# A change to a kernel

A Trainium2 kernel in raw Bass. Each change is traced through the code before it is run; then its result is given, and at the end why.

## The inputs

From the reference program:

~~~python
D_MODEL = 1024
BATCH = 1
SEQ = 256
DEPTH = 2
N_MEM = 256
D_MIX = D_MODEL
HGRN_DK = 128
HGRN_DV = 128
HGRN_WIDTH = D_MIX // 2
HGRN_HEADS = HGRN_WIDTH // HGRN_DV
HGRN_KW = HGRN_HEADS * HGRN_DK
FOX_DH = 64
FOX_WIDTH = D_MIX - HGRN_WIDTH
FOX_HEADS = FOX_WIDTH // FOX_DH
CHUNK = 64
Q_BLOCK = 128
D_FF = 2816
CROSS_HEADS = 4
CROSS_DH = D_MODEL // CROSS_HEADS
EPS = 1e-6
N_IN = 2 * HGRN_KW + 2 * HGRN_WIDTH + 3 * FOX_WIDTH + FOX_HEADS
HEAD_DIM = 64
ROPE_THETA = 500000.0
ROT_DIMS = HEAD_DIM // 4
NORM_EPS = 1e-6
MASK_BIG = 1e30
NSA_HEADS = 8
NSA_KV_GROUPS = 2
NSA_HPG = NSA_HEADS // NSA_KV_GROUPS
CMP_LEN = 32
CMP_STRIDE = 16
CMP_HIDDEN = 2 * HEAD_DIM
SEL_LEN = 64
SEL_TOPN = 16
SEL_LOCAL = 2
WIN_LEN = 512
DIL_HEADS = 8
DIL_PAIRS = ((128, 1), (512, 4), (2048, 16))
MLA_HEADS = 16
MLA_Q_RANK = 256
MLA_KV_RANK = 128
MLA_NOPE = 64
MLA_ROPE = 32
MLA_V = 64
NSA_Q_W = NSA_HEADS * HEAD_DIM
NSA_KV_W = NSA_KV_GROUPS * HEAD_DIM
NSA_GATE_W = 3 * NSA_HEADS
def setup_inputs(seed=0):
    out = dict(first_inputs(seed))
    for name, value in second_inputs(seed + 1).items():
        if name != "x":
            out[name + "_2"] = value
    return out
def setup_inputs(seed=0):
    import zlib
    import numpy as np
    out = dict(_drawn_inputs(seed))
    spreads = {}
    factors = {'cross_norm': 7.37,
     'mem_norm': 4.362,
     'ffn1_norm_2': 4.638,
     'ffn2_norm_2': 5.34,
     'mix_norm_2': 5.552,
     'nsa_cmp_pos_k_2': 8.0,
     'mla_q_norm_2': 8.0,
     'mla_kv_norm_2': 8.0,
     'final_norm_2': 8.08,
     'nsa_cmp_pos_v_2': 2.952}
    for name, (base, spread) in spreads.items():
        noise = np.random.default_rng([zlib.crc32(name.encode()), seed]).standard_normal(out[name].shape)
        drawn = base * np.exp(spread * noise) if base else spread * noise
        out[name] = jnp.asarray(drawn.astype(out[name].dtype))
    for name, factor in factors.items():
        out[name] = (out[name] * factor).astype(out[name].dtype)
    return out
~~~

## The kernel

This version passes the check below. Parts that the changes do not touch are left out, as marked.

~~~python
import numpy as np
import concourse.bass as bass
from concourse import mybir
F32 = mybir.dt.float32
F32R = mybir.dt.float32r
ALU = mybir.AluOpType
ACTF = mybir.ActivationFunctionType
AX = mybir.AxisListType
P = 128
D = 1024
S = 256
NT = S // P
KT = D // P
# ... lines 14 to 19 left out
HEADS_F, DH_F = 8, 64
CH = 16
BL = 64
# ... lines 23 to 34 left out
SLOT = KT * 512
ACC, GU = (0, 1, 2, 3), ((4, 5), (6, 7))
def shape_constants():
# ... lines 38 to 41 left out
    count = np.zeros((S, S), int)
# ... lines 43 to 77 left out
class Signal:
    counting = True
    def __init__(self, nc, name, by=1):
        self.sem, self.by = nc.alloc_semaphore(name), by
        self.value, self.raised = {}, 0
    def __getitem__(self, key):
        return self.sem, self.value.get(key, 0) if Signal.counting else self.value[key]
    def tick(self, key):
        self.raised += self.by
        if Signal.counting:
            assert key not in self.value, key
            self.value[key] = self.raised
        assert self.value[key] == self.raised, key
        return self.sem, self.by
# ... lines 92 to 105 left out
def carve(arena, limit):
    at = [0]
# ... lines 108 to 116 left out
    take.at = at
    return take
def program(nc, a, c, out):
    def sb(name, shape):
        return nc.alloc_sbuf_tensor(name, shape, F32)
    psum = nc.alloc_psum_tensor("psum", [P, 8, 512], F32)
# ... lines 123 to 126 left out
    ident = sb("ident", [P, P])
# ... lines 128 to 134 left out
    ARENA = 26 * 1024 + 256
# ... lines 136 to 142 left out
    arena, arena_r = place("arena", [P, ARENA])
    hT, heads_hi = place("heads_hi", [P, KT, S])
    final_gain, heads_lo = place("heads_lo", [P, KT, S])
    hat, hat_r = place("hat", [P, NT, D])
    gate, _ = place("gate", [P, 2, S])
    hidden, _ = place("hidden", [P, 2, S])
    _, piece_room = place("piece_room", [P, 3, KT * P], back=NT * D + 4 * S)
    ring, ring_r = place("ring", [P, 2, SLOT])
# ... lines 151 to 158 left out
    def signal(name, by=1):
        signals.append(Signal(nc, name, by))
        return signals[-1]
    x_in, mem_in, setup_in = signal("x_in", 16), signal("mem_in", 16), signal("setup_in", 16)
    mix_in, wide_in, stored = signal("mix_in", 16), signal("wide_in", 16), signal("stored", 16)
    ring_in = [signal(f"ring_in{s}", 16) for s in range(2)]
    gu_in = [signal(f"gu_in{s}", 16) for s in range(2)]
    dn_in = [signal(f"dn_in{s}", 16) for s in range(2)]
    x_new, squared, mean_square, rms, hat_done = (signal(n) for n in ("x_new", "squared", "mean_square", "rms", "hat_done"))
    turned, h_hi, h_lo, h_act, h_dve = (signal(n) for n in ("turned", "h_hi", "h_lo", "h_act", "h_dve"))
    gu_hi, gu_lo, dn_hi, dn_lo = (signal(n) for n in ("gu_hi", "gu_lo", "dn_hi", "dn_lo"))
    gu_done, gu_cross, gu_sum, dn_done = signal("gu_done"), signal("gu_cross"), signal("gu_sum"), signal("dn_done")
    gated, combined, hid_hi_done, hid_lo_done = (signal(n) for n in ("gated", "combined", "hid_hi", "hid_lo"))
    product, product_out = signal("product"), signal("product_out")
    mem_ready, mem_turned, mem_T = signal("mem_ready"), signal("mem_turned"), signal("mem_T")
    setup_pe, setup_act, setup_dve, setup_pool = (signal(f"setup_{n}") for n in ("pe", "act", "dve", "pool"))
    gates_act, gates_dve, keys_done, zeroed, head_rms = (signal(n) for n in ("gates_act", "gates_dve", "keys_done", "zeroed", "head_rms"))
    spread, spread_relu, spread_exp, spread_q, spread_sum = (signal(n) for n in ("spread", "spread_relu", "spread_exp", "spread_q", "spread_sum"))
    picked, diag_sum, diag_done = (signal(n) for n in ("picked", "diag_sum", "diag_done"))
    lin_scored, lin_added, lin_summed, lin_out = (signal(n) for n in ("lin_scored", "lin_added", "lin_summed", "lin_out"))
    oh_act, oh_done, fox_z, fox_u, fox_c = (signal(n) for n in ("oh_act", "oh_done", "fox_z", "fox_u", "fox_c"))
    scored, masked, biased, exped, summed, gate_in, scaled = (signal(n) for n in ("scored", "masked", "biased", "exped", "summed", "gate_in", "scaled"))
    prob_turned, prob_T, weighed = signal("prob_turned"), signal("prob_T"), signal("weighed")
# ... lines 182 to 187 stand in the diff
    even_pe, even_pos, even_gate, even_sig, even_hid = (signal(f"even_{n}") for n in ("pe", "pos", "gate", "sig", "hid"))
    even_kv, even_pc, even_exp = (signal(f"even_{n}") for n in ("kv", "pc", "exp"))
    mla_pe, kr_in = signal("mla_pe"), signal("kr_in")
    latent_sq, latent_mean, latent_rms, latent_hat, latent_act, latent_dve = (signal(f"latent_{n}") for n in ("sq", "mean", "rms", "hat", "act", "dve"))
    turn, cycle, emptied_by = [0], [8], [None] * 8
    def bank(PE, emptied, b=None):
        if b is None:
            b = turn[0] % cycle[0]
            turn[0] += 1
        if emptied_by[b]:
            PE.wait_ge(*emptied_by[b])
        emptied_by[b] = emptied
        return b
    FFN_NORM = (0, 3, 4, 7, 9, 11, 12, 14)
    MIX_NORM = lambda l: 4 * l + 1
    CROSS_NORM = lambda l: 4 * l + 2
    END1, EVEN_NORM, MLA_NORM, END2 = 8, 10, 13, 15
    gain_of = {}
    for l in range(DEPTH):
        for n, g in ((4 * l, 0), (4 * l + 1, 1), (4 * l + 2, 2), (4 * l + 3, 4)):
            gain_of[n] = lambda k, g=g, l=l: gains[:, g, l, k:k + 1]
        for n, g in ((FFN_NORM[4 + 2 * l], 5), ((EVEN_NORM, MLA_NORM)[l], 6), (FFN_NORM[5 + 2 * l], 7)):
            gain_of[n] = lambda k, g=g, l=l: gains[:, g, l, k:k + 1]
    ffn_w = [tuple(a[f"ffn{n}_w_{part}"][l] for part in ("gate", "up", "down")) for l in range(DEPTH) for n in (1, 2)]
    ffn_w += [tuple(a[f"ffn{n}_w_{part}_2"][l] for part in ("gate", "up", "down")) for l in range(DEPTH) for n in (1, 2)]
    def act_square(ACT, n, i, half):
        ACT.wait_ge(*(x_in["x"] if n == 0 else x_new[n, i, half]))
        if i > 0:
            ACT.wait_ge(*squared[n, i - 1, half])
        ACT.activation(squares_junk[half], x[:, i, half * 512:(half + 1) * 512], ACTF.Square, scale=float(D) ** -0.5,
                       accum_out=stat[:, 2 * i + half:2 * i + half + 1]).then_inc(*squared.tick((n, i, half)))
# ... lines 219 to 221 left out
    def dve_norm(DVE, n, i):
        r = stat[:, 4 + i:5 + i]
        DVE.wait_ge(*squared[n, i, 1])
# ... lines 225 to 227 left out
        DVE.tensor_scalar(hat[:, i, :], x[:, i, :], r, None, ALU.mult).then_inc(*hat_done.tick((n, i)))
    def pool_norm(POOL, n):
        for i in range(NT):
            r = stat[:, 4 + i:5 + i]
            POOL.wait_ge(*mean_square[n, i])
            POOL.tensor_tensor(r, r, power[:, 0:1], ALU.pow).then_inc(*rms.tick((n, i)))
    def pe_turn(PE, n, emptied):
        for k0 in range(0, KT, 4):
            PE.wait_ge(*hat_done[n, 0])
            banks = [bank(PE, emptied(k)) for k in range(k0, k0 + 4)]
            for k, b in zip(range(k0, k0 + 4), banks):
                PE.transpose(psum[:, b, 0:P], hat[:, 0, k * P:(k + 1) * P], ident[:, :])
            PE.wait_ge(*hat_done[n, 1])
            for k, b in zip(range(k0, k0 + 4), banks):
                PE.transpose(psum[:, b, P:S], hat[:, 1, k * P:(k + 1) * P], ident[:, :]).then_inc(*turned.tick((n, k)))
            turned_at.update({(n, k): b for k, b in zip(range(k0, k0 + 4), banks)})
    turned_at, product_at, misc_at, out_at, heads_at, score_at = {}, {}, {}, {}, {}, {}
    prob_at, mem_at, rot_at, diag_at, lin_at = {}, {}, {}, {}, {}
    def act_parts(ACT, n, hi):
        for k in range(KT):
            ACT.wait_ge(*turned[n, k])
            ACT.activation(hi[:, k, :], psum[:, turned_at[n, k], 0:S], ACTF.Copy,
                           scale=gain_of[n](k)).then_inc(*h_hi.tick((n, k)))
    def dve_parts(DVE, n, hi, lo):
        for k in range(KT):
            DVE.wait_ge(*h_hi[n, k])
            DVE.scalar_tensor_tensor(lo[:, k, :], psum[:, turned_at[n, k], 0:S], gain_of[n](k), hi[:, k, :].bitcast(F32),
                                     ALU.mult, ALU.subtract).then_inc(*h_lo.tick((n, k)))
    def act_plain(ACT, n):
        for k in range(0, KT, 2):
            ACT.wait_ge(*turned[n, k])
            ACT.activation(hT[:, k, :], psum[:, turned_at[n, k], 0:S], ACTF.Copy,
                           scale=gain_of[n](k)).then_inc(*h_act.tick((n, k)))
    def dve_plain(DVE, n):
        for k in range(1, KT, 2):
            DVE.wait_ge(*turned[n, k])
            DVE.tensor_scalar(hT[:, k, :], psum[:, turned_at[n, k], 0:S], gain_of[n](k), None,
                              ALU.mult).then_inc(*h_dve.tick((n, k)))
    def plain_done(n, k):
        return (h_act if k % 2 == 0 else h_dve)[n, k]
# ... lines 268 to 272 left out
    def weights(name, k, n, of=None):
        return (of or ring)[:, slot_of[name], 0:k * n].rearrange("p (k n) -> p k n", k=k)
    def sp_load(SP, name, src, emptied=None):
        if emptied:
            SP.wait_ge(*emptied)
        SP.dma_start(weights(name, src.shape[1], src.shape[2]), src).then_inc(*ring_in[slot_of[name]].tick(name))
    def loaded(name):
        return ring_in[slot_of[name]][name]
    take = carve(arena_r, ARENA)
# ... lines 282 to 286 left out
    take = carve(arena, ARENA)
# ... lines 288 to 311 left out
    def sp_ffn(SP, f, before_end=None):
# ... lines 313 to 321 left out
    def act_gu_hi(ACT, f, b, j):
        s = b % 2
        ACT.wait_ge(*gu_in[s][f, b, 1])
        ACT.activation(gu_hi_t[:, s, j, :], flat(gu_w[:, s, j, :, :]), ACTF.Copy).then_inc(*gu_hi.tick((f, b, j)))
    def dve_gu_lo(DVE, f, b, j):
        s = b % 2
        DVE.wait_ge(*gu_hi[f, b, j])
        DVE.tensor_tensor(gu_lo_t[:, s, j, :], flat(gu_w[:, s, j, :, :]), gu_hi_t[:, s, j, :].bitcast(F32),
                          ALU.subtract).then_inc(*gu_lo.tick((f, b, j)))
    def act_dn_hi(ACT, f, b):
        s = b % 2
        ACT.wait_ge(*dn_in[s][f, b])
        ACT.activation(dn_hi_t[:, s, :], dn_w[:, s, :], ACTF.Copy).then_inc(*dn_hi.tick((f, b)))
    def dve_dn_lo(DVE, f, b):
        s = b % 2
        DVE.wait_ge(*dn_hi[f, b])
        DVE.tensor_tensor(dn_lo_t[:, s, :], dn_w[:, s, :], dn_hi_t[:, s, :].bitcast(F32),
                          ALU.subtract).then_inc(*dn_lo.tick((f, b)))
# ... lines 340 to 349 left out
    def pe_ffn(PE, f):
# ... lines 351 to 353 left out
        for b in range(FB):
            s = b % 2
            for j in range(2):
                g = bank(PE, gu_sum[f, b], GU[s][j])
                PE.wait_ge(*(gu_hi if b == 0 else gu_lo)[f, b, j])
                for k in range(KT):
                    if b == 0 and j == 0:
                        PE.wait_ge(*h_lo[n, k])
# ... lines 362 to 390 left out
    def act_ffn(ACT, f):
# ... lines 392 to 396 left out
        for b in range(FB):
            s = b % 2
            ACT.wait_ge(*gu_done[f, b])
            ACT.activation(cross_t[:, s, :, :], psum[:, GU[s][0]:GU[s][1] + 1, S:2 * S], ACTF.Copy).then_inc(*gu_cross.tick((f, b)))
# ... lines 401 to 405 left out
            ACT.activation(hid_hi_t[:, s, :], hidden[:, s, :], ACTF.Copy).then_inc(*hid_hi_done.tick((f, b)))
# ... lines 407 to 414 left out
    def dve_ffn(DVE, f):
# ... lines 416 to 420 left out
        for b in range(FB):
# ... lines 422 to 430 left out
            DVE.tensor_tensor(hid_lo_t[:, s, :], hidden[:, s, :], hid_hi_t[:, s, :].bitcast(F32),
                              ALU.subtract).then_inc(*hid_lo_done.tick((f, b)))
# ... lines 433 to 454 left out
    def out_chunk(st, ch, of=None):
        return weights(out_load(st, ch // 2), KT, 512, of)[:, (ch % 2) * kc:(ch % 2 + 1) * kc, :]
    def act_out_hi(ACT, st, at, ch):
        ACT.wait_ge(*loaded(out_load(st, ch // 2)))
        ACT.activation(out_hi_part(at, ch), out_chunk(st, ch), ACTF.Copy).then_inc(*out_hi.tick((st, ch)))
    def dve_out_lo(DVE, st, at, ch):
        DVE.wait_ge(*out_hi[st, ch])
        DVE.tensor_tensor(out_chunk(st, ch, ring_r), out_chunk(st, ch), out_hi_part(at, ch).bitcast(F32),
                          ALU.subtract).then_inc(*out_lo.tick((st, ch)))
# ... lines 464 to 485 left out
    def dve_out(DVE, st, n, next_ffn=None):
# ... lines 487 to 497 left out
    def head_hi(st, k, n=1):
        at = heads_lo[:, 4 + k:4 + k + n, :] if st == "even" and k < 4 else heads_hi[:, k:k + n, :]
        return flat(at)
    def head_lo(st, k, n=1):
        at = heads_hi[:, k - 4:k - 4 + n, :] if st == "even" and k >= 4 else heads_lo[:, k:k + n, :]
        return flat(at)
    def act_store(ACT, st, k, n, ready, gain=1.0):
        ACT.wait_ge(*ready)
        ACT.activation(head_hi(st, k, n), psum[:, heads_at[st, k], 0:n * S], ACTF.Copy, scale=gain).then_inc(*store_hi.tick((st, k)))
    def dve_store(DVE, st, k, n, gain=1.0):
        DVE.wait_ge(*store_hi[st, k])
        DVE.scalar_tensor_tensor(head_lo(st, k, n), psum[:, heads_at[st, k], 0:n * S], gain, head_hi(st, k, n).bitcast(F32),
                                 ALU.mult, ALU.subtract).then_inc(*store_lo.tick((st, k)))
# ... lines 511 to 517 left out
        for i, (at, w) in enumerate(SEGS):
# ... lines 519 to 545 left out
    def dve_pair_diag(DVE, A, s, room, gate=None):
# ... lines 547 to 557 left out
        DVE.tensor_tensor(room["diag"].rearrange("p e i n -> p (e i) n"), ident[:, :].unsqueeze(1).to_broadcast([P, 2 * NT, P]),
                          bc(inv, 2 * NT, P), ALU.mult).then_inc(*scaled.tick((A, s)))
# ... lines 560 to 563 left out
        for o, i, at in ((0, 0, 0), (P, 1, P), (S, 1, 2 * P)):
# ... lines 565 to 568 left out
    def act_pair_T(ACT, A, s, room):
# ... lines 570 to 572 left out
        ACT.activation(room["pT"][:, s % 2], psum[:, 4:6, 0:W_PAIR], ACTF.Copy).then_inc(*prob_T.tick((A, s)))
    def pe_pair_weigh(PE, A, s, room, tile, v, first=True, last=True, more=None, b=6):
# ... lines 575 to 587 left out
    def pe_project_T(PE, key, w, c0, m, src, emptied, norm=None, n_k=KT, b=None):
        b = product_at[key] = bank(PE, emptied, b)
        for k in range(n_k):
            if norm is not None:
                PE.wait_ge(*plain_done(norm, k))
            t = PE.matmul(psum[0:m, b, 0:S], w[:, k, c0:c0 + m], src[:, k, :], start=(k == 0), stop=(k == n_k - 1))
        t.then_inc(*product.tick(key))
    def pe_project_N(PE, key, w, c0, n, i, src, emptied, norm=None, b=None):
        b = product_at[key] = bank(PE, emptied, b)
        for k in range(KT):
            if norm is not None:
                PE.wait_ge(*plain_done(norm, k))
            t = PE.matmul(psum[:, b, 0:n], src[:, k, i * P:(i + 1) * P], w[:, k, c0:c0 + n], start=(k == 0), stop=(k == KT - 1))
        t.then_inc(*product.tick(key))
    def act_product(ACT, key, dst, m, n, fn=ACTF.Copy):
        ACT.wait_ge(*product[key])
        ACT.activation(dst, psum[0:m, product_at[key], 0:n], fn).then_inc(*product_out.tick(key))
    def pe_mem_turn(PE, l):
        PE.wait_ge(*mem_ready["hat"])
        for kt in range(KT):
# ... lines 608 to 610 left out
            t.then_inc(*mem_turned.tick((l, kt)))
    def act_mem_T(ACT, l):
        for kt in range(KT):
            ACT.wait_ge(*mem_turned[l, kt])
            ACT.activation(memT[:, kt, :], psum[:, mem_at[l, kt], 0:S], ACTF.Copy,
                           scale=gains[:, 3, l, kt:kt + 1]).then_inc(*mem_T.tick((l, kt)))
    def pe_mem_k(PE, l, n):
        w = (l, f"wk{n // 4}")
        PE.wait_ge(*mem_T[l, KT - 1])
        PE.wait_ge(*loaded(w))
        pe_project_T(PE, (l, "mk", n), weights(w, KT, 512), (n % 4) * P, P, memT, product_out[l, "mk", n])
    def pe_mem_v(PE, l, n, b=None):
        w = (l, f"wv{n // 2}")
        PE.wait_ge(*loaded(w))
        pe_project_N(PE, (l, "mv", n), weights(w, KT, 512), 0, 512, n % 2, memT, product_out[l, "mv", n], b=b)
    def act_mem_k(ACT, l, n):
        act_product(ACT, (l, "mk", n), mem_k[:, n, :], P, S)
    def act_mem_v(ACT, l, n):
        act_product(ACT, (l, "mv", n), mem_v[:, n % 2, (n // 2) * 512:(n // 2 + 1) * 512], P, 512)
    take = carve(arena, ARENA)
    hy_q, hy_k, t1 = (take(HEADS_H, S) for _ in range(3))
    MIX_PARTS = take.at[0]
    t2, q1, q2 = (take(HEADS_H, S) for _ in range(3))
    early = take(4 * HEADS_H * S)
    hy_z, hy_u, hy_m, hy_d = (early[:, n * HEADS_H * S:(n + 1) * HEADS_H * S].rearrange("p (h s) -> p h s", h=HEADS_H) for n in range(4))
    xds = early.rearrange("p (r c t s) -> p r c t s", r=2, t=CH, s=CH)
    g0 = take(HEADS_H, S + 1)
# ... lines 638 to 647 stand in the diff
    by_head = lambda ap: ap.rearrange("p i (h n) -> p (i h) n", n=P)
    qf, kf = take(HEADS_F // 2, S), take(HEADS_F // 2, S)
    vf = take(NT, 512)
    pick = take(512)
    hy_mask = take(NT, S)
    fz, fu, fc = (take(S)[0:HEADS_F, :] for _ in range(3))
    fox_at = take.at[0]
    take(S + 8)
    fm_parts, fox_pick = arena_r[0:104, fox_at:fox_at + S], arena_r[0:104, fox_at + S:fox_at + S + 8]
    fox_take = carve(arena, ARENA)
    fox_take.at[0] = fox_room_at
# ... lines 659 to 661 left out
    W_IN_AT = {"q": 0, "z": 512, "vh": 1024, "hg": 1536, "qf": 2048, "kf": 2560, "vf": 3072, "fg": 3584}
    JOBS = [("vf", 0), ("vf", 1)] + [(part, j) for part in ("qf", "kf") for j in range(4)] + [("fg", 0)]
    JOBS += [("mk", n) for n in range(4, 8)]
    jobs_at, rest = [], list(JOBS)
    for n in range(len(SPREAD)):
        take_n = -(-len(rest) // (len(SPREAD) - n))
        jobs_at.append(rest[:take_n])
        rest = rest[take_n:]
    def sp_hybrid(SP, l):
        f = 2 * l
        w_in = by_rows(a["w_in"][l])
        half = lambda name, h: by_rows(a[name][l])[:, :, h * 512:(h + 1) * 512]
        part = lambda name, n=512: w_in[:, :, W_IN_AT[name]:W_IN_AT[name] + n]
# ... lines 675 to 681 stand in the diff
        sp_load(SP, (l, "qf"), part("qf"), product[l, "vh", 1])
        sp_load(SP, (l, "kf"), part("kf"), product[l, "vf", 1])
        sp_load(SP, (l, "fg"), part("fg", HEADS_F), product[l, "qf", 3])
        sp_load(SP, (l, "wk1"), half("cross_wk", 1), product[l, "kf", 3])
        sp_load(SP, (l, "wv0"), half("cross_wv", 0), product[l, "fg", 0])
        sp_load(SP, (l, "wo0"), half("w_out", 0), product[l, "mk", 7])
        sp_load(SP, (l, "wo1"), half("w_out", 1), product[l, "mv", 1])
        sp_load(SP, (l, "wv1"), half("cross_wv", 1), out_done[("mix", l), 1, 1])
        sp_load(SP, (l, "wq0"), half("cross_wq", 0), out_done[("mix", l), 3, 1])
        sp_load(SP, (l, "wq1"), half("cross_wq", 1), product[l, "mv", 3])
        sp_load(SP, (l, "co0"), half("cross_wo", 0), product[l, "cq", 3])
        sp_load(SP, (l, "co1"), half("cross_wo", 1), product[l, "cq", 7])
        sp_ffn_start(SP, f + 1, weighed[("cross", l), CROSS_HEADS - 1])
        sp_ffn_split(SP, f + 1, 0)
    def pe_job(PE, l, part, j):
        n = MIX_NORM(l)
        if part == "mk":
            return pe_mem_k(PE, l, j)
        if part == "mv":
            return pe_mem_v(PE, l, j)
        if j == 0:
# ... lines 703 to 721 stand in the diff
            if step < len(SPREAD):
                for part, j in jobs_at[step]:
                    pe_job(PE, l, part, j)
                pe_diagonal_sums(PE, l, step)
            if step % 2 == 0 and step > 0:
                pe_linear_scores(PE, l, step // 2 - 1)
            if step % 2 == 1 and step > 2:
                pe_linear_sums(PE, l, step // 2 - 1)
        cycle[0] = 8
        n_pairs = HEADS_F // 2
        weigh = lambda j: pe_pair_weigh(PE, st, j, fox_room, 4 + j, lambda e, kt: vf[:, kt, (2 * j + e) * HD:(2 * j + e + 1) * HD], b=6 + j % 2)
        PE.wait_ge(*fox_c[l, "lo"])
        PE.wait_ge(*product_out[l, "kf", 3])
# ... lines 735 to 760 left out
    def pe_linear_scores(PE, l, h):
# ... lines 762 to 772 left out
        for cc in range(4):
            kt, r = cc // 2, (cc % 2) * BL
# ... lines 775 to 780 left out
    def pe_linear_sums(PE, l, h, b=None):
        dst, vs = aT[:, h % 2, :], slice(h * P, (h + 1) * P)
        PE.wait_ge(*lin_added[l, h])
        PE.wait_ge(*product_out[l, "vh", 1])
# ... lines 785 to 789 left out
    def pe_linear_heads(PE, l):
        st = ("mix", l)
        PE.wait_ge(*oh_done[l, "scaled"])
        for k in range(0, HEADS_H, 2):
            b = heads_at[st, k] = bank(PE, store_lo[st, k], 6 + k // 2)
            for e in range(2):
                for i in range(NT):
                    t = PE.transpose(psum[:, b, e * S + i * P:e * S + (i + 1) * P], oh[:, i, (k + e) * P:(k + e + 1) * P], ident[:, :])
            t.then_inc(*heads_turned.tick((l, k)))
    def act_job(ACT, l, part, j):
        if part == "mk":
            act_mem_k(ACT, l, j)
        elif part == "mv":
            act_mem_v(ACT, l, j)
        elif part == "fg":
            ACT.wait_ge(*fox_z[l])
            ACT.activation(fu, fz, ACTF.Abs).then_inc(*fox_u.tick((l, "abs")))
            ACT.wait_ge(*fox_u[l, "abs"])
            ACT.activation(fu, fu, ACTF.Exp, scale=-1.0).then_inc(*fox_u.tick((l, "exp")))
            ACT.wait_ge(*fox_u[l, "exp"])
            ACT.activation(fu, fu, ACTF.Ln, bias=1.0).then_inc(*fox_u.tick((l, "ln")))
        elif part in ("vf", "vh", "hg"):
            act_product(ACT, (l, part, j), {"vf": vf, "vh": vh, "hg": hg}[part][:, j, :], P, 512, ACTF.Silu if part == "hg" else ACTF.Copy)
        else:
            act_product(ACT, (l, part, j), {"z": hy_z, "q": hy_q, "qf": qf, "kf": kf}[part][:, j, :], P, S,
                        ACTF.Silu if part == "q" else ACTF.Copy)
    def act_hybrid(ACT, l):
# ... lines 817 to 826 stand in the diff
        ACT.wait_ge(*gates_act[l, "abs"])
        ACT.activation(flat(hy_u), flat(hy_u), ACTF.Exp, scale=-1.0).then_inc(*gates_act.tick((l, "exp")))
        ACT.wait_ge(*gates_dve[l, "d"])
        ACT.activation(flat(q1), flat(hy_d), ACTF.Ln).then_inc(*gates_act.tick((l, "ln_d")))
        for j in range(4):
            act_job(ACT, l, "q", j)
        ACT.wait_ge(*gates_dve[l, "forget"])
        ACT.activation(flat(t2), flat(t1), ACTF.Ln).then_inc(*gates_act.tick((l, "ln_f")))
        for j in range(2):
            act_job(ACT, l, "hg", j)
        for dst, key in ((q1, "q1"), (q2, "q2")):
            ACT.wait_ge(*gates_dve[l, key])
            ACT.activation(flat(dst), flat(dst), ACTF.Exp).then_inc(*gates_act.tick((l, key)))
        for I in range(1, BL // CH):
            ACT.wait_ge(*gates_dve[l, "k1", I])
            for h in range(HEADS_H):
                t = ACT.activation(k1[:, h, :, I, 0:CH * I], k1[:, h, :, I, 0:CH * I], ACTF.Exp)
            t.then_inc(*gates_act.tick((l, "k1", I)))
        ACT.wait_ge(*gates_dve[l, "k2"])
        ACT.activation(flat(k2), flat(k2), ACTF.Exp).then_inc(*gates_act.tick((l, "k2")))
        for j in range(2):
            act_job(ACT, l, "vh", j)
# ... lines 849 to 881 left out
    def act_linear_out(ACT, l, h):
        ACT.wait_ge(*lin_summed[l, h])
        ACT.activation(oh[:, :, h * P:(h + 1) * P], psum[:, lin_at[l, h, "out"], 0:S].rearrange("p (i n) -> p i n", i=NT),
                       ACTF.Copy).then_inc(*lin_out.tick((l, h)))
    def act_diagonal(ACT, l, s):
        xd = xds[:, s % 2]
        ACT.wait_ge(*spread[l, s])
        ACT.activation(flat(xd), flat(xd), ACTF.Relu, scale=-1.0).then_inc(*spread_relu.tick((l, s)))
        ACT.wait_ge(*spread_relu[l, s])
        ACT.activation(flat(xd), flat(xd), ACTF.Exp, scale=-1.0).then_inc(*spread_exp.tick((l, s)))
    def dve_fox_logit(DVE, l):
        DVE.wait_ge(*product[l, "fg", 0])
        DVE.tensor_scalar(fz, psum[0:HEADS_F, product_at[l, "fg", 0], 0:S], fox_bias[:, l:l + 1], None, ALU.add).then_inc(*fox_z.tick(l))
    def dve_fox_gate(DVE, l):
        DVE.wait_ge(*fox_z[l])
        DVE.wait_ge(*fox_u[l, "ln"])
        DVE.scalar_tensor_tensor(fz, fz, 0.0, fu, ALU.min, ALU.subtract).then_inc(*fox_c.tick((l, "log")))
        DVE.wait_ge(*fox_c[l, "log"])
        DVE.tensor_tensor_scan(fc, ones[0:HEADS_F, 0:S], fz, 0.0, ALU.mult, ALU.add).then_inc(*fox_c.tick((l, "sum")))
# ... lines 901 to 914 left out
    def dve_gates(DVE, l):
        oml = bc(lower[:, 1, l, :], HEADS_H, S)
        DVE.wait_ge(*product_out[l, "z", 3])
# ... lines 918 to 927 left out
    def dve_log_forget(DVE, l):
# ... lines 929 to 936 left out
        DVE.tensor_tensor(flat(t1), flat(hy_u), flat(t1), ALU.subtract).then_inc(*gates_dve.tick((l, "f3")))
# ... lines 938 to 944 left out
        DVE.tensor_tensor(flat(hy_z), flat(hy_z), flat(q1), ALU.subtract).then_inc(*gates_dve.tick((l, "z_ln")))
# ... lines 946 to 955 left out
        DVE.tensor_tensor(t2, g0[:, :, 1:S + 1], hy_z, ALU.subtract).then_inc(*gates_dve.tick((l, "gk")))
    def dve_decayed(DVE, l):
        for dst, n, key in ((q1, CH, "q1"), (q2, BL, "q2")):
            v4 = lambda ap: ap.rearrange("p h (c t) -> p h c t", t=n)
            DVE.tensor_tensor(v4(dst), v4(g0[:, :, 1:S + 1]), bc(g0[:, :, 0:S:n], HEADS_H, S // n, n),
                              ALU.subtract).then_inc(*gates_dve.tick((l, key)))
        gk = g0[:, :, 1:S + 1].rearrange("p h (c s) -> p h c s", s=BL)
        kk = hy_k.rearrange("p h (c s) -> p h c s", s=BL)
        for I in range(1, BL // CH):
            n = CH * I
            DVE.tensor_tensor(k1[:, :, :, I, 0:n], bc(g0[:, :, n:S:BL], HEADS_H, S // BL, n), gk[:, :, :, 0:n],
                              ALU.subtract).then_inc(*gates_dve.tick((l, "k1", I)))
        for cc, at in ((1, 0), (2, 64), (3, 192)):
# ... lines 969 to 972 left out
        DVE.wait_ge(*product_out[l, "q", 3])
# ... lines 974 to 976 left out
        for I in range(1, BL // CH):
            n = CH * I
            DVE.tensor_tensor(k1[:, :, :, I, 0:n], k1[:, :, :, I, 0:n], kk[:, :, :, 0:n], ALU.mult)
        for cc, at in ((1, 0), (2, 64), (3, 192)):
            n = BL * cc
            t = DVE.tensor_tensor(k2[:, :, at:at + n], k2[:, :, at:at + n], hy_k[:, :, 0:n], ALU.mult)
        t.then_inc(*keys_done.tick(l))
    def dve_diagonal(DVE, l, s):
# ... lines 985 to 992 left out
        DVE.tensor_tensor(xds[:, s % 2], gq, gk, ALU.subtract).then_inc(*spread.tick((l, s)))
    def dve_diagonal_pick(DVE, l, s):
# ... lines 995 to 997 left out
            DVE.wait_ge(*mix_in[l, "mask"])
        DVE.tensor_tensor(dtmp, psum[:, diag_at[l, s], :], pick, ALU.mult).then_inc(*picked.tick((l, s)))
        DVE.wait_ge(*picked[l, s])
        DVE.tensor_reduce(dsum, dtmp.rearrange("p (t s) -> p t s", s=CH), AX.X, ALU.add).then_inc(*diag_sum.tick((l, s)))
        DVE.wait_ge(*diag_sum[l, s])
        for j in range(4):
            o = T * S + 32 * j
            t = DVE.tensor_copy(diag[32 * j:32 * j + 32, h % 2, o:o + 32], dsum[32 * j:32 * j + 32, :])
# ... lines 1006 to 1012 stand in the diff
        dve_diagonal(DVE, l, 0)
        for step in range(len(SPREAD) + 1):
            if step + 1 < len(SPREAD):
                dve_diagonal(DVE, l, step + 1)
            if 1 <= step <= len(SPREAD):
                dve_diagonal_pick(DVE, l, step - 1)
            if step < len(SPREAD):
                h, T = SPREAD[step]
# ... lines 1021 to 1027 left out
            if step % 2 == 0 and step > 0:
                h = step // 2 - 1
                dst, dg, ps = aT[:, h % 2, :], diag[:, h % 2, :], psum[:, lin_at[l, h], :]
# ... lines 1031 to 1047 left out
        DVE.tensor_tensor(oh, oh, hg, ALU.mult).then_inc(*oh_done.tick((l, "gated")))
# ... lines 1049 to 1051 left out
        n_pairs = HEADS_F // 2
# ... lines 1053 to 1058 left out
            if step <= n_pairs:
                dve_pair_diag(DVE, st, step - 1, fox_room)
            if step >= 2:
                dve_store(DVE, st, 4 + step - 2, 1)
            if step == n_pairs:
                dve_out_lo(DVE, st, MIX_PARTS, 1)
        for ch in (2, 3):
            dve_out_lo(DVE, st, MIX_PARTS, ch)
        dve_out(DVE, st, CROSS_NORM(l))
# ... lines 1068 to 1075 stand in the diff
        pool_norm(POOL, CROSS_NORM(l))
    take = carve(arena, OUT_PARTS)
    cross_qT = take(KT, S)
    cross_p, cross_pT, cross_diag = take(CROSS_HEADS, 2 * S), take(2, 2 * S), take(NT, P)
    cross_mx, cross_nb, cross_sums, cross_inv = (take(CROSS_HEADS, NT) for _ in range(4))
    CROSS_SCALE = float(CROSS_DH) ** -0.5
    PIECES = 2 * KT // 2
    CROSS_HEADS_AT = (0, 1, 6, 7)
    def cross_piece(l, p, of):
        return weights((l, f"wq{p // 4}"), KT, 512, of)[:, :, (p % 4) * P:(p % 4 + 1) * P]
    def piece_hi(p):
        return piece_room[:, (p + 2) % 3, :].rearrange("p (k n) -> p k n", k=KT)
    def act_piece(ACT, l, p):
        if p < PIECES:
            ACT.wait_ge(*loaded((l, f"wq{p // 4}")))
            if p >= 3:
                ACT.wait_ge(*product[l, "cq", p - 3])
            else:
                ACT.wait_ge(*(turned[CROSS_NORM(l), KT - 1] if p > 0 else squared[CROSS_NORM(l), 1, 1]))
            ACT.activation(piece_hi(p), cross_piece(l, p, ring), ACTF.Copy).then_inc(*cq_hi.tick((l, p)))
    def dve_piece(DVE, l, p):
        if p < PIECES:
            DVE.wait_ge(*cq_hi[l, p])
            DVE.tensor_tensor(cross_piece(l, p, ring_r), cross_piece(l, p, ring), piece_hi(p).bitcast(F32),
                              ALU.subtract).then_inc(*cq_lo.tick((l, p)))
# ... lines 1101 to 1121 left out
    def pe_cross_query(PE, l, p):
# ... lines 1123 to 1125 left out
        for ps, (w, h) in enumerate(((piece_hi(p), heads_hi), (piece_hi(p), heads_lo), (cross_piece(l, p, ring_r), heads_hi))):
            for k in range(KT):
                if p == 0 and ps == 0:
                    PE.wait_ge(*h_lo[n, k])
                t = PE.matmul(psum[:, b, 0:S], w[:, k, :], h[:, k, :], start=(ps == 0 and k == 0), stop=(ps == 2 and k == KT - 1))
        t.then_inc(*product.tick((l, "cq", p)))
    def pe_cross_scores(PE, l, h):
        st = ("cross", l)
        PE.wait_ge(*product_out[l, "cq", 2 * h + 1])
# ... lines 1135 to 1144 left out
        for kt in range(NT):
# ... lines 1146 to 1166 left out
    def act_cross_T(ACT, l, h):
# ... lines 1168 to 1171 left out
        ACT.activation(cross_pT[:, h % 2, :], psum[:, prob_at[st, h], :], ACTF.Copy).then_inc(*prob_T.tick((st, h)))
# ... lines 1173 to 1241 left out
    def act_rotate(ACT, key, rows, ready, room):
        ACT.wait_ge(*ready)
        ACT.activation(room[0:rows, 0, :], psum[0:rows, product_at[key], 0:S], ACTF.Copy).then_inc(*rot_raw.tick(key))
    def pe_rotate(PE, key, rows, room, swap, b=None):
        b = rot_at[key] = bank(PE, rot_part[key], b)
        PE.wait_ge(*rot_raw[key])
        PE.matmul(psum[0:rows, b, 0:S], swap, room[0:rows, 0, :], start=True, stop=True).then_inc(*rot_swapped.tick(key))
    def dve_rotate(DVE, key, rows, room, dst, cos, sin):
        DVE.wait_ge(*rot_raw[key])
        DVE.tensor_tensor(dst, room[0:rows, 0, :], cos, ALU.mult)
        DVE.wait_ge(*rot_swapped[key])
        DVE.tensor_tensor(room[0:rows, 1, :], psum[0:rows, rot_at[key], 0:S], sin, ALU.mult).then_inc(*rot_part.tick(key))
        DVE.wait_ge(*rot_part[key])
        DVE.tensor_tensor(dst, dst, room[0:rows, 1, :], ALU.add).then_inc(*rot_done.tick(key))
    take = carve(arena, OUT_PARTS)
# ... lines 1257 to 1308 left out
    def act_ev_piece(ACT, p):
        ACT.wait_ge(*ev_loaded(p))
        if p >= 3:
            ACT.wait_ge(*product[ev_key(p - 3)])
        else:
            ACT.wait_ge(*(turned[EVEN_NORM, KT - 1] if p > 0 else squared[EVEN_NORM, 1, 1]))
        ACT.activation(piece_hi(p), ev_weight(p, ring, arena), ACTF.Copy).then_inc(*ev_hi.tick(p))
    def dve_ev_piece(DVE, p):
        DVE.wait_ge(*ev_hi[p])
        DVE.tensor_tensor(ev_weight(p, ring_r, arena_r), ev_weight(p, ring, arena), piece_hi(p).bitcast(F32),
                          ALU.subtract).then_inc(*ev_lo.tick(p))
    def act_ev_tokens(ACT):
        for k in range(KT):
            ACT.wait_ge(*plain_done(EVEN_NORM, k))
        ACT.activation(ev_parts[:, 0, :, :], hT[:, :, :], ACTF.Copy).then_inc(*ev_hi.tick("tokens"))
    def dve_ev_tokens(DVE):
        DVE.wait_ge(*ev_hi["tokens"])
        DVE.tensor_tensor(ev_parts[:, 1, :, :], hT[:, :, :], ev_parts[:, 0, :, :].bitcast(F32), ALU.subtract).then_inc(*ev_lo.tick("tokens"))
    def ev_passes(p):
        w_hi, w_lo = piece_hi(p), ev_weight(p, ring_r, arena_r)
        return [(w[:, k, :], ev_parts[:, c, k, :], n) for n, (w, c) in enumerate(((w_hi, 0), (w_hi, 1), (w_lo, 0))) for k in range(KT)]
    def pe_ev_split(PE, name, j, emptied, b=None, between=None):
        p = EV_SPLIT.index((name, j))
        key = ev_key(p)
# ... lines 1333 to 1341 left out
        t.then_inc(*product.tick(key))
    def sp_even(SP):
# ... lines 1344 to 1356 left out
        SP.wait_ge(*product["even", "vs", 1])
# ... lines 1358 to 1378 left out
    def pe_even_rotated(PE, name, j, load, c0, last=None):
        key = "even", name, j
        if j == 0:
            PE.wait_ge(*loaded(("even", load[0])))
# ... lines 1383 to 1385 left out
    def pe_even(PE):
# ... lines 1387 to 1392 left out
        for j in range(2):
            b = misc_at["pos", j] = bank(PE, even_pos[j])
            PE.transpose(psum[:, b, 0:CMP_LEN], posr[0:CMP_LEN, j, :], ident[0:CMP_LEN, 0:CMP_LEN]).then_inc(*even_pe.tick(("pos", j)))
# ... lines 1396 to 1454 left out
    def pe_even_later(PE, m):
        name, j = EV_LATER[m]
        if name == "vb":
            if j == 0:
                PE.wait_ge(*loaded(("even", "vb")))
# ... lines 1460 to 1474 left out
    def pe_even_weigh(PE, u):
        j, br = EV_STEPS[u]
        if u == 0:
            PE.wait_ge(*product_out["even", "vw", 1])
            PE.wait_ge(*even_kv["vcn"])
            PE.wait_ge(*pc_T[3])
        if u == 8:
            PE.wait_ge(*product_out["even", "vb", 1])
# ... lines 1483 to 1493 left out
    def act_even(ACT):
# ... lines 1495 to 1512 left out
        for i in range(NT):
            ACT.activation(ev_gates[:, i, :], psum[:, product_at["even", "vw", i], P:P + 24], ACTF.Exp, scale=-1.0).then_inc(*even_gate.tick(i))
# ... lines 1515 to 1528 left out
        for h2 in range(4):
            ACT.wait_ge(*even_pe["pcT", h2])
            ACT.activation(flat(pcT[0:NCMP, 2 * h2:2 * h2 + 2, :]), psum[0:NCMP, misc_at["pcT", h2], :], ACTF.Copy).then_inc(*pc_T.tick(h2))
# ... lines 1532 to 1577 left out
    def dve_even(DVE):
# ... lines 1579 to 1626 left out
        DVE.tensor_tensor(pc, pc, bc(pcs, NT * 8, NCMP), ALU.subtract).then_inc(*even_pc.tick(("less", 0)))
# ... lines 1628 to 1669 left out
    take = carve(arena, OUT_PARTS)
# ... lines 1671 to 1698 left out
    def pe_mla_rope(PE, g):
# ... lines 1700 to 1704 left out
        t.then_inc(*product.tick(("mla", "rope", g)))
    def pe_mla_kq(PE, s):
# ... lines 1707 to 1711 left out
        t.then_inc(*product.tick(("mla", "kq", s)))
    def pe_mla_v(PE, half):
        for i in range(NT):
            b = product_at["mla", "v", half, i] = bank(PE, product_out["mla", "v", half, i], 2 + 2 * half + i)
            v0 = MLA_H * MLA_NOPE + half * 512
            PE.matmul(psum[:, b, :], cT[:, 2, i * P:(i + 1) * P], wkv[:, v0:v0 + 512], start=True, stop=True).then_inc(*product.tick(("mla", "v", half, i)))
    def pe_mla(PE):
        n = MLA_NORM
        pe_turn(PE, n, lambda k: plain_done(n, k))
        PE.wait_ge(*loaded(("mla", "in")))
# ... lines 1722 to 1728 left out
        for k, b in enumerate(banks):
            misc_at["latent", k] = b
            PE.transpose(psum[:, b, P:S], ch_hat[:, 1, k * P:(k + 1) * P], ident[:, :]).then_inc(*mla_pe.tick(("latent", k)))
# ... lines 1732 to 1738 left out
        PE.wait_ge(*loaded(("mla", "uq")))
        PE.wait_ge(*latent_done(2))
        PE.wait_ge(*latent_done(1))
        for step in range(-3, ML_PAIRS + 1):
# ... lines 1743 to 1745 left out
            if 0 <= s < ML_PAIRS:
                PE.wait_ge(*product_out["mla", "kq", s])
# ... lines 1748 to 1763 left out
    def pe_mla_weigh(PE, s):
        if s == 0:
            PE.wait_ge(*product_out["mla", "v", 1, 1])
        pe_pair_weigh(PE, "mla", s, mla_room, s, lambda e, kt: vn[:, kt, (2 * s + e) * HD:(2 * s + e + 1) * HD])
    def act_mla(ACT):
# ... lines 1769 to 1773 left out
        ACT.wait_ge(*product_out["mla", "in", 1])
# ... lines 1775 to 1778 left out
        for k in (0, 2):
            ACT.wait_ge(*mla_pe["latent", k])
            ACT.activation(cT[:, k, :], psum[:, misc_at["latent", k], 0:S], ACTF.Copy, scale=small[:, 10 + k:11 + k]).then_inc(*latent_act.tick(k))
# ... lines 1782 to 1837 left out
    def pool_mla(POOL):
        POOL.wait_ge(*latent_mean[0])
        POOL.tensor_tensor(stat[:, 32:36], stat[:, 32:36], power[:, 0:4], ALU.pow).then_inc(*latent_rms.tick(0))
# ... lines 1841 to 1845 left out
    def sp_setup(SP):
        SP.dma_start(x[:, :, :], a["x"][0].rearrange("(i p) d -> p i d", p=P)).then_inc(*x_in.tick("x"))
        SP.dma_start(ident[:, :], c["ident"]).then_inc(*setup_in.tick("ident"))
# ... lines 1849 to 1856 left out
    def pe_setup(PE):
        PE.wait_ge(*setup_in["fox_bias", DEPTH - 1])
        b = misc_at["gains"] = bank(PE, setup_act["gains"])
        PE.transpose(psum[:, b, 0:P], gr, ident[:, :]).then_inc(*setup_pe.tick("gains"))
        b = misc_at["small"] = bank(PE, setup_dve["small"])
        PE.transpose(psum[:, b, 0:13], sm[0:13], ident[0:13, 0:13]).then_inc(*setup_pe.tick("small"))
    def act_setup(ACT):
# ... lines 1864 to 1871 left out
        ACT.activation(gains[:, :, :, :].rearrange("p n l k -> p (n l k)"), psum[:, misc_at["gains"], 0:P],
                       ACTF.Copy).then_inc(*setup_act.tick("gains"))
# ... lines 1874 to 1877 left out
    def dve_setup(DVE):
# ... lines 1879 to 1885 left out
        t.then_inc(*mem_ready.tick("hat"))
# ... lines 1887 to 1892 left out
        DVE.tensor_tensor(e1, small[:, 6:10], mxv, ALU.subtract).then_inc(*setup_dve.tick("less"))
# ... lines 1894 to 1902 left out
        DVE.tensor_tensor(lower[:, 0, 0, :], e0, e0, ALU.subtract).then_inc(*setup_dve.tick("lb0"))
        DVE.wait_ge(*setup_dve["lb0"])
        DVE.tensor_tensor(lower[:, 0, 1, :], e1, e0, ALU.subtract).then_inc(*setup_dve.tick("lb"))
# ... lines 1906 to 1911 left out
    def pool_setup(POOL):
        POOL.memset(ones[:, :], 1.0)
        POOL.memset(power[:, :], -0.5).then_inc(*setup_pool.tick("power"))
        POOL.wait_ge(*setup_pool["power"])
        pool_norm(POOL, 0)
        POOL.wait_ge(*setup_dve["mem"])
        POOL.tensor_tensor(stat[:, 16:18], stat[:, 16:18], power[:, 0:2], ALU.pow).then_inc(*setup_pool.tick("mem"))
# ... lines 1919 to 1921 left out
    def dve_end(DVE, name, n):
        DVE.wait_ge(*hat_done[n, NT - 1])
        DVE.wait_ge(*wide_in[name])
        for i in range(NT):
            for half in range(2):
                cs = slice(half * 512, (half + 1) * 512)
                DVE.tensor_tensor(x[:, i, cs], hat[:, i, cs], wide[:, cs], ALU.mult).then_inc(*x_new.tick((n + 1, i, half)))
# ... lines 1929 to 2055 left out
~~~

## The check

Each version is built for the chip and then run in the instruction-level simulator with its race detector on. The run must end, and the outputs must be finite and agree with the reference within bounds. A version can fail by a data race, a semaphore race, a deadlock, NaN or inf, wrong values, a read of memory that it has not written, or a refusal by the build. The simulator fills memory that was never written with NaN and refuses most reads of bytes that still belong to an earlier tile.

## Change 1, to the kernel above

~~~diff
--- before.py
+++ after.py
@@ -182,6 +182,8 @@
     heads_turned, store_hi, store_lo = signal("heads_turned"), signal("store_hi"), signal("store_lo")
     out_hi, out_lo, out_done = (signal(n) for n in ("out_hi", "out_lo", "out_done"))
     cq_hi, cq_lo = signal("cq_hi"), signal("cq_lo")
+    zq_hi, zq_lo, h_plain = signal("zq_hi"), signal("zq_lo"), signal("h_plain")
+    q_in = [signal(f"q_in{h}", 16) for h in range(2)]
     ev_hi, ev_lo, qa_in = signal("ev_hi"), signal("ev_lo"), signal("qa_in", 16)
     rot_raw, rot_swapped, rot_part, rot_done = (signal(n) for n in ("rot_raw", "rot_swapped", "rot_part", "rot_done"))
     doubled, cut, pc_T = signal("doubled"), signal("cut"), signal("pc_T")
@@ -638,10 +640,12 @@
     fox_room_at = take.at[0]
     k1 = take(HEADS_H, S // BL, BL // CH, BL)
     take(32)
+    zq_tokens_lo = arena_r[:, take.at[0]:take.at[0] + KT * S].rearrange("p (k n) -> p k n", k=KT)
     k2 = take(HEADS_H, 384)
     diag = take(2, 512)
     aT = take(2, 512)
     dtmp, dsum = take(512), take(32)
+    zq_rooms = arena_r[:, take.at[0]:take.at[0] + 5 * KT * P].rearrange("p (m k n) -> p m k n", m=5, k=KT)
     vh, hg = (take(NT, 512) for _ in range(2))
     oh = flat(t1).rearrange("p (i n) -> p i n", i=NT)
     oh_sq = t2.rearrange("p (i h) n -> p i (h n)", i=NT)
@@ -675,7 +679,10 @@
         SP.wait_ge(*dn_done[f, FB - 1, 1])
         SP.dma_start(pick, c["pick"]).then_inc(*mix_in.tick((l, "pick")))
         SP.dma_start(hy_mask, c["causal"]).then_inc(*mix_in.tick((l, "mask")))
-        sp_load(SP, (l, "q"), part("q"), product[l, "mk", 3])
+        for h in range(2):
+            SP.wait_ge(*product[l, "mk", 2 * h + 1])
+            SP.dma_start(weights((l, "q"), KT, 512)[:, :, h * 256:(h + 1) * 256],
+                         part("q")[:, :, h * 256:(h + 1) * 256]).then_inc(*q_in[h].tick(l))
         sp_load(SP, (l, "hg"), part("hg"), product[l, "z", 3])
         sp_load(SP, (l, "vh"), part("vh"), product[l, "q", 3])
         sp_load(SP, (l, "vf"), part("vf"), product[l, "hg", 1])
@@ -703,19 +710,80 @@
             PE.wait_ge(*loaded((l, part)))
         emptied = fox_z[l] if part == "fg" else product_out[l, part, j]
         if part in ("vf", "vh", "hg"):
-            pe_project_N(PE, (l, part, j), weights((l, part), KT, 512), 0, 512, j, hT, emptied, n)
+            pe_project_N(PE, (l, part, j), weights((l, part), KT, 512), 0, 512, j, hT, emptied)
         elif part == "fg":
-            pe_project_T(PE, (l, part, j), weights((l, part), KT, HEADS_F), 0, HEADS_F, hT, emptied, n)
+            pe_project_T(PE, (l, part, j), weights((l, part), KT, HEADS_F), 0, HEADS_F, hT, emptied)
         else:
-            pe_project_T(PE, (l, part, j), weights((l, part), KT, 512), j * P, P, hT, emptied, n)
+            pe_project_T(PE, (l, part, j), weights((l, part), KT, 512), j * P, P, hT, emptied)
+    ZQ = [(part, j) for part in ("z", "q") for j in range(4)]
+    def zq_hi_part(p):
+        return zq_rooms[:, p] if p < 5 else piece_room[:, (p + 2) % 3 if p == 7 else p - 4, :].rearrange("p (k n) -> p k n", k=KT)
+    def zq_weight(l, p, of):
+        part, j = ZQ[p]
+        return weights((l, part), KT, 512, of)[:, :, j * P:(j + 1) * P]
+    def act_zq(ACT, l, p):
+        part, j = ZQ[p]
+        n = MIX_NORM(l)
+        ACT.wait_ge(*(loaded((l, "z")) if part == "z" else q_in[j // 2][l]))
+        if p in (5, 6):
+            ACT.wait_ge(*squared[n, 1, 1])
+        elif p == 7:
+            ACT.wait_ge(*turned[n, KT - 1])
+        ACT.activation(zq_hi_part(p), zq_weight(l, p, ring), ACTF.Copy).then_inc(*zq_hi.tick((l, p)))
+    def dve_zq(DVE, l, p):
+        DVE.wait_ge(*zq_hi[l, p])
+        DVE.tensor_tensor(zq_weight(l, p, ring_r), zq_weight(l, p, ring), zq_hi_part(p).bitcast(F32),
+                          ALU.subtract).then_inc(*zq_lo.tick((l, p)))
+    def pe_zq(PE, l, p):
+        key, n = (l,) + ZQ[p], MIX_NORM(l)
+        PE.wait_ge(*zq_lo[l, p])
+        b = product_at[key] = bank(PE, product_out[key])
+        w_hi, w_lo = zq_hi_part(p), zq_weight(l, p, ring_r)
+        for m, (w, h) in enumerate(((w_hi, heads_lo), (w_hi, zq_tokens_lo), (w_lo, heads_lo))):
+            for k in range(KT):
+                if p == 0:
+                    PE.wait_ge(*(h_hi if m == 0 else h_lo)[n, k])
+                t = PE.matmul(psum[:, b, 0:S], w[:, k, :], h[:, k, :], start=(m == 0 and k == 0), stop=(m == 2 and k == KT - 1))
+        t.then_inc(*product.tick(key))
+    def turned_tile(n, k):
+        return psum[:, turned_at[n, k], k % 2 * S:(k % 2 + 1) * S]
+    def pe_turn_pairs(PE, n):
+        PE.wait_ge(*hat_done[n, 0])
+        for k in range(KT):
+            if k % 2 == 0:
+                b = bank(PE, h_plain[n, k + 1])
+            turned_at[n, k] = b
+        for i in range(NT):
+            PE.wait_ge(*hat_done[n, i])
+            for k in range(KT):
+                t = PE.transpose(turned_tile(n, k)[:, i * P:(i + 1) * P], hat[:, i, k * P:(k + 1) * P], ident[:, :])
+                if i == NT - 1 and k % 2 == 1:
+                    t.then_inc(*turned.tick((n, k)))
+    def act_zq_tokens(ACT, n):
+        for k in range(KT):
+            ACT.wait_ge(*turned[n, k // 2 * 2 + 1])
+            ACT.activation(heads_lo[:, k, :], turned_tile(n, k), ACTF.Copy, scale=gain_of[n](k)).then_inc(*h_hi.tick((n, k)))
+    def dve_zq_tokens(DVE, n):
+        for k in range(KT):
+            DVE.wait_ge(*h_hi[n, k])
+            DVE.scalar_tensor_tensor(zq_tokens_lo[:, k, :], turned_tile(n, k), gain_of[n](k), heads_lo[:, k, :].bitcast(F32),
+                                     ALU.mult, ALU.subtract).then_inc(*h_lo.tick((n, k)))
+    def act_hybrid_plain(ACT, n):
+        for k in range(KT):
+            ACT.wait_ge(*h_lo[n, k])
+            ACT.activation(hT[:, k, :], turned_tile(n, k), ACTF.Copy, scale=gain_of[n](k)).then_inc(*h_plain.tick((n, k)))
     def pe_hybrid(PE, l):
         st, n = ("mix", l), MIX_NORM(l)
         pe_mem_turn(PE, l)
-        for j in range(4):
+        for j in range(3):
             pe_mem_k(PE, l, j)
-        pe_turn(PE, n, lambda k: plain_done(n, k))
-        for part, count in (("z", 4), ("q", 4), ("hg", 2), ("vh", 2)):
-            for j in range(count):
+        pe_turn_pairs(PE, n)
+        pe_mem_k(PE, l, 3)
+        for p in range(len(ZQ)):
+            pe_zq(PE, l, p)
+        PE.wait_ge(*h_plain[n, KT - 1])
+        for part in ("hg", "vh"):
+            for j in range(2):
                 pe_job(PE, l, part, j)
         cycle[0] = 4
         for step in range(len(SPREAD) + 1):
@@ -817,10 +885,20 @@
         st, n, f = ("mix", l), MIX_NORM(l), 2 * l
         ACT.wait_ge(*dn_done[f, FB - 1, 1])
         act_mem_T(ACT, l)
-        for j in range(4):
+        for p in range(4):
+            act_zq(ACT, l, p)
+        for j in range(3):
             act_mem_k(ACT, l, j)
-        act_plain(ACT, n)
-        for j in range(4):
+        act_zq_tokens(ACT, n)
+        for p in (4, 5):
+            act_zq(ACT, l, p)
+        act_mem_k(ACT, l, 3)
+        act_hybrid_plain(ACT, n)
+        for j in range(2):
+            act_job(ACT, l, "z", j)
+        for p in (6, 7):
+            act_zq(ACT, l, p)
+        for j in range(2, 4):
             act_job(ACT, l, "z", j)
         ACT.wait_ge(*product_out[l, "z", 3])
         ACT.activation(flat(hy_u), flat(hy_z), ACTF.Abs).then_inc(*gates_act.tick((l, "abs")))
@@ -1006,7 +1084,11 @@
         t.then_inc(*diag_done.tick((l, s)))
     def dve_hybrid(DVE, l):
         st, n = ("mix", l), MIX_NORM(l)
-        dve_plain(DVE, n)
+        for p in range(4):
+            dve_zq(DVE, l, p)
+        dve_zq_tokens(DVE, n)
+        for p in range(4, 8):
+            dve_zq(DVE, l, p)
         dve_gates(DVE, l)
         dve_log_forget(DVE, l)
         dve_decayed(DVE, l)
@@ -1068,8 +1150,10 @@
     def pool_hybrid(POOL, l):
         st, n = ("mix", l), MIX_NORM(l)
         POOL.wait_ge(*dn_done[2 * l, FB - 1, 1])
-        for v in (k1, diag, aT):
+        for v in (k1, aT):
             POOL.memset(v, 0.0)
+        POOL.wait_ge(*product[l, "q", 3])
+        POOL.memset(diag, 0.0)
         POOL.memset(g0[:, :, 0:1], 0.0).then_inc(*zeroed.tick(l))
         POOL.wait_ge(*oh_done[l, "mean"])
         POOL.tensor_tensor(stat[:, 8:16], stat[:, 8:16], power[:, 0:8], ALU.pow).then_inc(*head_rms.tick(l))
~~~

### Trace

1. The diff, hunk by hunk.
   - Signals: `zq_hi`, `zq_lo`, `h_plain` and `q_in[0..1]`.
   - Arena: `zq_tokens_lo` and `zq_rooms` are laid over later tiles.
   - SP: the q weight load splits into two column halves, each on its own semaphore.
   - PE: `pe_job` loses its norm waits. `pe_zq` runs three passes for z and q, and `pe_turn_pairs` puts two token tiles in each bank.
   - ACT: splits, token hi parts and a late `hT` are interleaved with the mem_k and z jobs.
   - DVE: `dve_plain` becomes `dve_zq` and `dve_zq_tokens`.
   - Pool: the `diag` and `g0` memsets move behind `product[l, "q", 3]`.

2. Arena, in fp32 words. `hy_q, hy_k, t1` end at 3072, `t2, q1, q2` at 6144, `early` at 10240, `g0` (4·257) at 11268, `k1` (4096) at 15364 and the pad at 15396.
   - `zq_tokens_lo` is 15396..17444. `k2` ends at 16932, `diag` at 17956, `aT` at 18980 and `dtmp, dsum` at 19524.
   - `zq_rooms` is 19524..24644. `vh`, `hg`, `qf`, `kf` and `vf` take 5·1024 words and also end at 24644, so `pick` begins just past the rooms.
   - The DMAs into `pick` and `hy_mask` miss both views. Everything stays below 26880, and no allocation grows.

3. Who overwrites `zq_tokens_lo` before PE has read it? It covers `k2` and the first 512 words of `diag`.
   - Pool clears only `k1` and `aT` early. `diag` comes after `product[l, "q", 3]`, the increment on the last q matmul.
   - DVE writes `k2` in `dve_decayed`, before its printed wait on `product_out[l, "q", 3]`. Those writes follow `g0`, which accumulates `t2`.
   - ACT makes `t2` in `ln_f`, after `for j in range(4): act_job(ACT, l, "q", j)`, and each of those jobs waits for its product. The exact DVE wait on `ln_f` lies in left-out lines, but the dataflow `t2` → `g0` → `k2` rests on it. The order holds through ACT.

4. Who overwrites `zq_rooms`? The first tenant is the ACT job "hg", then "vh", both queued after the q jobs. The "qf", "kf" and "vf" jobs come later still. On entry ACT has waited `dn_done[f, FB - 1, 1]`, so the FFN's arena use is over.

5. Rooms for p=5,6,7 are pieces 1, 2 and 0. `piece_room` starts 3072 words back, so pieces 0 and 1 are the two `hat` rows and piece 2 is `gate`+`hidden`.
   - p=5 waits only `squared[n, 1, 1]` while PE transposes `hat[:, 1]`. Is that a race? ACT reaches p=5 after `act_zq_tokens`, whose last trip waits `turned[n, 7]`, and that increment is on the last transpose of row 1. The suspicion ends there.
   - p=7 needs row 0, also finished by `turned[n, 7]`. p=6 touches neither row.

6. Ring. q uses the slot of wk0.
   - Half 0 (columns 0..255) waits mk 1 and half 1 waits mk 3. `pe_mem_k` reads columns (n%4)·128, so mk 2 and mk 3 read only 256..511.
   - `dve_zq(4)` writes q columns 0..127 in place while half 1 may be landing in 256..511, which is disjoint.
   - The Trainium skill's DMA page warns against two in-flight DMAs sharing a semaphore. Each half has its own, going 16 then 32 over the layers.
   - Nothing printed waits on `loaded((l, "q"))` any more, because z and q bypass `pe_job`.
   - "hg" replaces z after product z 3, and "vh" replaces q after product q 3. Those products follow every ACT, DVE and PE use of the slots.

7. Banks, with t the turn after the mem turn: mk0..2 take t..t+2, the pairs t+3..t+6 and mk3 t+7.
   - z0..z2 wait product_out mk0..2. z3, q0, q1 and q2 wait `h_plain` 1, 3, 5 and 7, and q3 waits product_out mk3.
   - Deadlock? ACT runs zq 0-3, mk0-2, tokens, zq 4-5, mk3, plain, z0-1, zq 6-7, z2-3. mk3 is issued right after the pair turns and needs nothing later from ACT. `h_plain` needs `h_lo`, which DVE makes after zq 0-3. z0 and z1 need no q weights. Half 1 of q needs mk3 only. No cycle appears.
   - Pool now gives `zeroed` after q3. DVE has finished all eight `dve_zq` before `dve_gates`, so q3 does not depend on `zeroed`. ACT's q jobs stand ahead of the `forget` wait, and q3's matmul waits for none of the gates.

8. Token parts. `heads_lo` holds the hi part, `zq_tokens_lo` the low part.
   - The passes are w_hi·hi, w_hi·lo and w_lo·hi, 24 matmuls with one start and one stop. p=0 waits `h_hi` on m=0 and `h_lo` afterwards, and later p follow in PE order.
   - Earlier reads of `heads_lo` and `hT` are closed by `dn_done`. `h_lo` also precedes each `hT` write.
   - PE waits `h_plain[n, 7]` before hg, which replaces every removed norm wait.

9. Pair banks. k=0 takes columns 0..255 and k=1 takes 256..511 of one bank. Only odd k tick `turned`, and `act_zq_tokens` rounds up: `turned[n, k // 2 * 2 + 1]`. PE writes again only after `h_plain` of the odd tile, which includes DVE's read of it.
   - Can two engines be in the bank at once? After `h_hi[n, 0]` DVE reads tile 0 while ACT reads tile 1 of the same bank, with nothing between them. The bytes are disjoint and both are reads, so this is no data hazard.
   - The Trainium skill's PSUM page says ScalarE and VectorE reads in one bank and quadrant still collide on the chip. That is a genuine hazard, opened on the first pair. `act_parts`/`dve_parts` keep one bank per k. Whether the simulator's detector reports read against read is not shown by the printed lines.

10. Legality. Copy, subtract and `scalar_tensor_tensor` use forms already present, with at most one PSUM input each. Pool touches only SBUF. The signals listed total about 114, under the 256 on the core, of which some are reserved. `slot_of` is left out but keyed by the same names.

11. Weighing. The layout, ring, queue order and counts close. What remains is the unordered ACT/DVE read pair in one bank. It would be met first, as a bank conflict, if reads alone count. Reads of disjoint columns do not alter values, so the likelier forecast is a pass. Among writes, the riskiest new access is `k2` over `zq_tokens_lo`, closed by ACT's q jobs standing ahead of `ln_f`.

Verdict before the run: it passes the check (chance of passing: 66 in 100).

### Result

The version failed with a data race.

~~~text
PsumBankConflict: PSUM bank conflict (core 0): DVE READ(psum) and the earlier Activation READ(psum) both use PSUM bank 7, partitions 0-31, and nothing orders them: the earlier instruction is Activation instruction #171 and engine DVE is only synchronized with Activation instructions through #170.
Prior Instruction I-13823 : ACT Activation wait:S[turned]>=9 out=[dt.float32r@heads_lo_r_54_set+256:[[2048, 128], [1, 256]]] in=[dt.float32@psum_set+3840:[[4096, 128], [1, 256]], 0, dt.float32@gains_set+17:[[128, 128], [1, 1]], 0] func=ActivationFunctionType.Copy  update:S[h_hi]++1
Current Instruction I-17491 : DVE TensorScalarPtr wait:S[h_hi]>=9 out=[dt.float32r@arena_r_50_set+15396:[[26880, 128], [1, 256]]] in=[dt.float32@psum_set+3584:[[4096, 128], [1, 256]], dt.float32@gains_set+16:[[128, 128], [1, 1]], dt.float32@heads_lo_r_54_set:[[2048, 128], [1, 256]]] op0=AluOpType.mult reverse0=False op1=AluOpType.subtract reverse1=False apply_transpose=False is_tensor_scalar_addr=False is_scalar_tensor_tensor=True is_tensor_tensor_scan=False negate_second_output=False  update:S[h_lo]++1
~~~

## Trying a fix

Step 9 found this pair. Bank 7 starts at word 3584: the Activation `turned>=9` reads tile 1 at 3840, gain 17; the DVE `h_hi>=9` reads tile 0 at 3584, gain 16. The latter knows Activation only through #170, tile 0's copy. `act_hybrid_plain` repeats the slip behind `h_lo[n, k]`.

~~~diff
--- before.py
+++ after.py
@@ -766,10 +766,10 @@
     def dve_zq_tokens(DVE, n):
         for k in range(KT):
-            DVE.wait_ge(*h_hi[n, k])
+            DVE.wait_ge(*h_hi[n, k // 2 * 2 + 1])
             DVE.scalar_tensor_tensor(zq_tokens_lo[:, k, :], turned_tile(n, k), gain_of[n](k), heads_lo[:, k, :].bitcast(F32),
                                      ALU.mult, ALU.subtract).then_inc(*h_lo.tick((n, k)))
     def act_hybrid_plain(ACT, n):
         for k in range(KT):
-            ACT.wait_ge(*h_lo[n, k])
+            ACT.wait_ge(*h_lo[n, k // 2 * 2 + 1])
             ACT.activation(hT[:, k, :], turned_tile(n, k), ACTF.Copy, scale=gain_of[n](k)).then_inc(*h_plain.tick((n, k)))
     def pe_hybrid(PE, l):
~~~

For each pair bank ACT now makes both hi copies, then DVE reads both tiles, then ACT reads both for `hT`. PE reuses the bank only after the odd `h_plain`. ACT finishes all eight hi copies without waiting for `h_lo`, so the odd waits add no cycle, and no count or tile size changes. What remains is a fault hidden behind this one, most likely in the left-out lines around `k2` or `zeroed`. A pass is likelier. Chance of passing: 80 in 100.

The patched version passed the check.

The pass confirms the two odd-tile waits together; the first answers the reported pair, the second was not tested alone, and the patched version was not run on a chip. The patch cures the fault and keeps two tiles per bank. It gives up the overlap of ACT and DVE inside a pair, while they may still work on different banks. No other printed place needs mending.

## Why change 1 failed

The deciding rule is the Trainium skill's PSUM page, and the message enforces it: two engines in one bank and quadrant at once collide, reads included, at disjoint columns too. Before the change `pe_turn` gave every k its own bank, and `act_plain` and `dve_plain` read even and odd k apart. Both reads are released by nearly the same event, so a chip would very likely be harmed (not run).

The trace in hindsight. Step 9 found the exact pair, then wrote "both are reads, so this is no data hazard". Step 11 ranked it away with "Reads of disjoint columns do not alter values". The PSUM page that step 9 cited says the opposite: such a collision raises `PSUM_COLLISION`, and colliding readers mostly get wrong data. The doubt about the detector could not be settled from the printed lines; the message settles it. Step 9 had itself called the pair a genuine hazard on the chip, so step 11 had no ground for saying that such reads leave values alone.

Step 9 also missed the second unordered pair, in `act_hybrid_plain`. At even k, ACT may read the even tile while DVE still reads the odd one, since the ACT work in between does not wait for DVE's odd tile. The patched version closes it with its second wait. The recounts of the arena and the pair banks hold.

To carry over. When a change packs two tiles into one PSUM bank, check that any two accesses by different engines to the same 32-partition quadrant of that bank are ordered, reads against reads and disjoint columns included.
